# A change to a kernel

A Trainium2 kernel in raw Bass. Each change is traced through the code before it is run; then its result is given, and at the end why.

## The inputs

From the reference program:

~~~python
D_MODEL = 1024
BATCH = 1
SEQ = 256
DEPTH = 2
MEM_LEN = 256
BRANCH_WIDTH = D_MODEL // 2
N_BRANCH = 4
RWKV_HEAD_DIM = 64
RWKV_HEADS = BRANCH_WIDTH // RWKV_HEAD_DIM
RWKV_LORA = 64
RWKV_GN_EPS = 64e-5
MLA_NOPE = 64
MLA_ROPE = 32
MLA_V = 64
MLA_HEADS = BRANCH_WIDTH // MLA_V
MLA_Q_LORA = 3 * D_MODEL // 8
MLA_KV_LORA = D_MODEL // 4
ROPE_THETA = 10000.0
Q_BLOCK = 128
CONV_KERNEL = 31
XATTN_HEADS = 4
XATTN_HEAD_DIM = BRANCH_WIDTH // XATTN_HEADS
DEEPNORM_ALPHA = (2.0 * DEPTH) ** 0.25
DEEPNORM_BETA = (8.0 * DEPTH) ** -0.25
LN_EPS = 1e-5
RMS_EPS = 1e-6
MASK_VALUE = -1e30
RWKV_SHIFT_COLS = 3 * BRANCH_WIDTH + 2 * RWKV_LORA
SPLIT_SIZES = (
    RWKV_SHIFT_COLS, BRANCH_WIDTH,
    MLA_Q_LORA, MLA_KV_LORA, MLA_ROPE, BRANCH_WIDTH,
    2 * BRANCH_WIDTH, BRANCH_WIDTH,
    BRANCH_WIDTH, BRANCH_WIDTH,
    N_BRANCH * D_MODEL,
)
SPLIT_POINTS = tuple(int(s) for s in np.cumsum(SPLIT_SIZES)[:-1])
IN_COLS = int(sum(SPLIT_SIZES))
CTX_LEN = 256
def setup_inputs(seed=0):
    out = dict(first_inputs(seed))
    for name, value in second_inputs(seed + 1).items():
        if name != "x":
            out[name + "_2"] = value
    return out
def setup_inputs(seed=0):
    import zlib
    import numpy as np
    out = dict(_drawn_inputs(seed))
    spreads = {}
    factors = {'mem': 6.805,
     'b_gate': 8.0,
     'rwkv_w2': 8.0,
     'rwkv_a0': 8.0,
     'rwkv_a2': 2.935,
     'rwkv_k_k': 8.0,
     'rwkv_k_a': 8.0,
     'rwkv_lnx_g': 8.0,
     'rwkv_lnx_b': 8.0,
     'mla_q_norm': 8.0,
     'mla_w_uq': 4.362,
     'mla_kv_norm': 8.0,
     'mla_w_ukv': 3.08,
     'conv_b': 8.0,
     'conv_ln_g': 8.0,
     'conv_ln_b': 8.0,
     'xattn_w_mem_kv': 6.552,
     'b_mod_2': 2.957,
     'g_pre_2': 8.0,
     'g_post_2': 8.0,
     'na_rpb_2': 8.0,
     'swa_sink_2': 8.0}
    for name, (base, spread) in spreads.items():
        noise = np.random.default_rng([zlib.crc32(name.encode()), seed]).standard_normal(out[name].shape)
        drawn = base * np.exp(spread * noise) if base else spread * noise
        out[name] = __import__('jax').numpy.asarray(drawn.astype(out[name].dtype))
    for name, factor in factors.items():
        out[name] = (out[name] * factor).astype(out[name].dtype)
    return out
~~~

## The kernel

This version passes the check below. Parts that the changes do not touch are left out, as marked.

~~~python
import math
from contextlib import ExitStack
import numpy as np
import concourse.bass as bass
from concourse import mybir
F32 = mybir.dt.float32
F32R = mybir.dt.float32r
I32 = mybir.dt.int32
ALU = mybir.AluOpType
ACT = mybir.ActivationFunctionType
AX = mybir.AxisListType
P = 128
D = 1024
KD = D // P
T = 256
NT = T // P
DEPTH = 2
W = 512
KW = W // P
HEADS = 8
# ... lines 21 to 25 left out
AT_MEM, AT_LAT, AT_MERGE, AT_WOUT = 24, 32, 68, 92
MODS = 18
# ... lines 28 to 32 left out
U_GR, U_GM, U_GC, U_GX = 32, 36, 40, 44
N_UNITS = 48
# ... lines 35 to 37 left out
for _name, _n in (("mu", 13), ("w0", 4), ("a0", 4), ("k_k", 4), ("k_a", 4), ("r_k", 4), ("lnx_g", 4),
                  ("lnx_b", 4), ("q_norm", 3), ("kv_norm", 2), ("conv_w", 4 * CONV_K), ("conv_b", 4),
                  ("conv_ln_g", 4), ("conv_ln_b", 4), ("b_gate", 32)):
    VEC1[_name] = _at
    _at += _n
# ... lines 43 to 50 stand in the diff
NCON = _at
def constants():
    c = np.zeros((P, NCON), np.float32)
    r = np.arange(P)[:, None]
    k = np.arange(P)[None, :]
    def put(name, a):
        c[:, CON[name]:CON[name] + a.shape[1]] = a
    put("ident", r == k)
    put("ones", np.ones((P, P)))
    put("head_ones", r // 64 == k // 64)
# ... lines 61 to 87 left out
def first_model(nc, io, x_tok, mod, out=None):
    with ExitStack() as ctx:
        def sb(name, shape, dt=F32):
            return ctx.enter_context(nc.sbuf_tensor("m1_" + name, shape, dt))
        con = sb("con", [P, NCON])
        ring = sb("ring", [P, RING, PAN])
        hT = sb("hT", [P, N_UNITS, T])
# ... lines 95 to 108 left out
        bank = ctx.enter_context(nc.psum_tensor("m1_bank", [P, 8, 512], F32))
        def wk(at, n):
            return work[:, at * T:(at + n) * T]
        def units(at, n):
            return wk(at, n).rearrange("p (u t) -> p u t", t=T)
        def c(name, n=P):
            return con[:, CON[name]:CON[name] + n]
        def v(name, i=0, rows=slice(0, P)):
            return vec[rows, VEC1[name] + i:VEC1[name] + i + 1]
        def A(i):
            return bank[:, 2 + i, :]
        ident = c("ident")
# ... lines 121 to 128 left out
        kmT, vmem = units(54, 4), wk(58, 4).rearrange("p (i c) -> p i c", c=W)
        padded = work[:, 62 * T:62 * T + KW * (T + CONV_K - 1)].rearrange("p (c t) -> p c t", c=KW)
        conv = units(67, 4)
        conv_sq = hT[:, U_CV:U_CV + 4, :]
# ... lines 133 to 135 left out
        AR = wk(49, 16).rearrange("p (g i s t) -> p g i s t", g=4, i=2, s=4)
        Bf, Kf = units(65, 4), units(69, 4)
        Btm = hT[:, 14:18, :].rearrange("p u t -> p (u t)").rearrange("p (i c) -> p i c", c=W)
# ... lines 139 to 152 stand in the diff
        yln = wk(0, 8).rearrange("p (i c) -> p i c", c=D)
        s = {n: ctx.enter_context(nc.semaphore("m1_" + n)) for n in (
            "slot0 slot1 slot2 slot3 loaded c_in c_act mrow_in mcol_ps vec_in rows_in x_in out_st panel_used g_full g_free "
# ... lines 156 to 165 stand in the diff
        G_PER = G_MERGE + 16
        SPLITS = 40
# ... lines 168 to 170 left out
        def _(sp):
            sp.dma_start(cosb[:, :].bitcast(I32), io["positions"]).then_inc(s["loaded"], 16)
            sp.dma_start(con[:, :], io["con"]).then_inc(s["loaded"], 16)
# ... lines 174 to 195 left out
        def _(pe):
            mm = nc.tensor.matmul
            def transpose(out, in_):
                return nc.tensor.transpose(out, in_, ident)
            pe.wait_ge(s["loaded"], 32)
            with pe.Fori(0, DEPTH) as l:
# ... lines 202 to 205 left out
                def flush(v):
                    pe.wait_ge(s["mrow_in"], l * MODS + v + 1)
                    for u in range(4):
                        at = (v % 2) * 512 + u * P
# ... lines 210 to 212 left out
                def modulation(panels):
                    for n in range(done[0], done[0] + panels):
                        v, half = n // 2, n % 2
                        w = panel(AT_MOD[n]).rearrange("p (k c) -> p k c", c=512)
                        if half == 0:
                            pe.wait_ge(s["c_act"], 1)
                            pe.wait_ge(s["g_free"], l * G_PER + G_MOD + v + 1)
                        for k in range(4):
                            at = 2 * (4 * half + k)
                            last = mm(bank[0:2, v % 2, :], cact[:, at:at + 2], w[:, k, :],
                                      start=(half == 0 and k == 0), stop=(half == 1 and k == 3))
                        last.then_inc(s["panel_used"], 1)
                        if half == 1 and v:
                            flush(v - 1)
                    done[0] += panels
# ... lines 228 to 234 left out
                def split_panel(c_, out):
                    pe.wait_ge(s["split_in"], l * SPLITS + c_ + 1)
                    w = ws[:, c_ % 3, :, :].rearrange("p h (u k c) -> p h u k c", u=2, k=KD)
                    for u in range(2):
                        for k in range(KD):
                            dst = out[:, u * T:(u + 1) * T]
# ... lines 241 to 320 left out
                for a in range(4):
# ... lines 322 to 327 left out
                    for h in range(nh):
                        out = A(h // 2)[:, (h % 2) * T:(h % 2 + 1) * T]
                        if a < 2:
                            last = mm(out, qf[0:96, h, i * P:(i + 1) * P], kf[0:96, h, :], start=True, stop=True)
# ... lines 332 to 338 stand in the diff
                            last = transpose(A(h // 2)[:, ((h % 2) * 2 + kt) * P:((h % 2) * 2 + kt + 1) * P],
                                             prob[:, h * T + kt * P:h * T + (kt + 1) * P])
# ... lines 341 to 357 left out
                for half, rhs in ((0, rsq[0:64, 0, :]), (1, pm[64:128, M_L, :])):
                    rows = slice(half * 64, half * 64 + 64)
                    for k in range(KW):
                        last = mm(A(2 * half + k // 2)[:, (k % 2) * T:(k % 2 + 1) * T],
                                  lora[rows, k * P:(k + 1) * P], rhs, start=True, stop=True)
                last.then_inc(s["wa_ps"], 1)
                pe.wait_ge(s["o_done"], 4 * l + 4)
                pe.wait_ge(s["ksq_in"], l + 1)
                for k in range(KW):
                    last = mm(A(4 + k // 2)[:, (k % 2) * T:(k % 2 + 1) * T], c("head_ones"), rsq[:, k, :],
                              start=True, stop=True)
                last.then_inc(s["knorm_ps"], 1)
                modulation(10)
# ... lines 371 to 397 stand in the diff
                        mm(A(b + 1), Kf[:, g, i * P:(i + 1) * P], rhs, start=True, stop=True)
                        for par in range(2):
# ... lines 400 to 460 stand in the diff
                pe.wait_ge(s["yn_in"], l + 1)
                for i in range(NT):
                    for k in range(KW):
                        last = transpose(A(4 + k // 2)[:, (k % 2) * T + i * P:(k % 2) * T + (i + 1) * P],
                                         Y[:, i, k * P:(k + 1) * P])
                last.then_inc(s["yt_ps"], 1)
                pe.wait_ge(s["xT_split"], 8 * l + 8)
                for q in range(8):
# ... lines 469 to 473 left out
                    if q == 0:
                        pe.wait_ge(s["rw_done"], l + 1)
                    pe.wait_ge(s["merged"], l * 8 + q + 1)
# ... lines 477 to 481 left out
                pe.wait_ge(s["merged"], 8 * (l + 1) + 1)
# ... lines 483 to 492 left out
        def _(act):
            a_ = nc.scalar.activation
            act.sem_inc(s["g_free"], 2)
# ... lines 496 to 500 left out
            with act.Fori(0, DEPTH) as l:
                def mod_column(v):
                    act.wait_ge(s["mcol_ps"], l * MODS + v + 1)
                    a_(mod[:, bass.ds(l * 144 + 8 * v, 8)], bank[:, v % 2, 0:8], ACT.Copy).then_inc(s["g_free"], 1)
                def modulation(v):
                    act.wait_ge(s["panel_used"], l * PANELS1 + AT_MOD[2 * v + 1] + 1)
                    at = (v % 2) * 512
                    a_(mrow[0:2, at:at + 512], bank[0:2, v % 2, :], ACT.Copy).then_inc(s["mrow_in"], 1)
                    if v:
                        mod_column(v - 1)
# ... lines 511 to 519 left out
                for n in range(4):
                    act.wait_ge(s["xT_ps"], 8 * l + n + 1)
                    i, q = n // 2, n % 2
                    a_(xT[:, 4 * q:4 * q + 4, i * P:(i + 1) * P],
                       A(n).rearrange("p (k t) -> p k t", t=P), ACT.Copy).then_inc(s["xT_sb"], 1)
                act.wait_ge(s["vec_in"], 32 * (l + 1))
                for n in range(24):
# ... lines 527 to 529 left out
                    a_(hT[:, 2 * n:2 * n + 2, :], bank[:, n % 2, :].rearrange("p (u t) -> p u t", t=T),
                       ACT.Copy if n < 16 else ACT.Silu).then_inc(s["g_free"], 1)
                    if 2 * n + 2 == U_CG + 4:
                        act.drain()
                        a_(hT[:, U_CG:U_CG + 4, :], hT[:, U_CG:U_CG + 4, :], ACT.Sigmoid).then_inc(s["conv_sg"], 1)
                act.drain()
                a_(lat_sq, hT[:, U_QL:U_QL + 5, :], ACT.Square).then_inc(s["lat_sq_in"], 1)
                for n in range(2):
                    act.wait_ge(s["panel_used"], l * PANELS1 + 25 + n)
                    a_(kmT[:, 2 * n:2 * n + 2, :], bank[:, n, :].rearrange("p (u t) -> p u t", t=T),
                       ACT.Copy).then_inc(s["g_free"], 1)
                for n in range(2):
                    act.wait_ge(s["panel_used"], l * PANELS1 + 28)
                    a_(vmem[:, n, :], bank[:, n, :], ACT.Copy).then_inc(s["g_free"], 1)
# ... lines 544 to 546 left out
                a_(padded[:, 0, 0:T], A(1)[:, 0:T], ACT.Sqrt, bias=eps5[:, :], scale=1.0 / W).then_inc(s["cstd_in"], 1)
# ... lines 548 to 563 left out
                for n in range(2):
                    act.wait_ge(s["k_ps"], 2 * l + n + 1)
                    for j in range(2):
                        a_(kf[0:64, 4 * n + 2 * j:4 * n + 2 * j + 2, :],
                           A(((5, 0), (1, 2))[n][j])[0:64, :].rearrange("p (h t) -> p h t", t=T), ACT.Copy)
                act.wait_ge(s["panel_used"], l * PANELS1 + AT_LAT + 4)
                for i in range(NT):
                    last = a_(vm[:, i, :], A(3 + i), ACT.Copy)
                last.then_inc(s["v_sb"], 1)
                for a in range(4):
                    nh = 8 if a < 2 else 4
                    sc = 1.0 if a < 2 else 128 ** -0.5
                    act.wait_ge(s["sm_in"], 4 * l + a + 1)
                    for h in range(nh):
                        src = prob[:, h * T:(h + 1) * T] if a < 2 else A(h // 2)[:, (h % 2) * T:(h % 2 + 1) * T]
# ... lines 579 to 592 stand in the diff
                    a_(sw[:, k, :], A(k // 2)[:, (k % 2) * T:(k % 2 + 1) * T], ACT.Sigmoid, bias=v("w0", k))
                for k in range(KW):
                    last = a_(sa[:, k, :], A(2 + k // 2)[:, (k % 2) * T:(k % 2 + 1) * T], ACT.Sigmoid, bias=v("a0", k))
                last.then_inc(s["wa_in"], 1)
                act.wait_ge(s["kk_in"], l + 1)
                a_(rsq, kk, ACT.Square).then_inc(s["ksq_in"], 1)
                act.wait_ge(s["knorm_ps"], l + 1)
# ... lines 600 to 632 stand in the diff
                act.wait_ge(s["ystd_req"], 2 * l + 2)
                a_(small[:, 48:64], small[:, 32:48], ACT.Sqrt, bias=eps_gn[:, :], scale=1.0 / 64).then_inc(s["ystd_in"], 1)
                act.wait_ge(s["yt_ps"], l + 1)
# ... lines 636 to 638 left out
                last.then_inc(s["yaff_in"], 1)
                high(24)
                high(25)
                for q in range(8):
                    for p in range(2):
# ... lines 644 to 646 left out
                        if p == 0:
                            act.wait_ge(s["merged"], l * 8 + q + 1)
# ... lines 649 to 654 left out
                    act.sem_inc(s["sig_in"], 1)
# ... lines 656 to 660 left out
        def _(dve):
# ... lines 662 to 665 left out
            dve.sem_inc(s["merged"], 1)
            dve.sem_inc(s["layer_done"], 1)
# ... lines 668 to 692 left out
            def over_heads(x, n):
                return x.unsqueeze(1).broadcast_to([x.shape[0], n, x.shape[-1]])
            with dve.Fori(0, DEPTH) as l:
                def split_x(n0, ready):
                    for n in range(4):
                        dve.wait_ge(s[ready], 4 * l + n + 1 if ready == "xT_sb" else 8 * l + n0 + n + 1)
                        i, q = n // 2, n % 2
                        at = (slice(0, P), slice(4 * q, 4 * q + 4), slice(i * P, (i + 1) * P))
# ... lines 701 to 745 left out
                for n in range(2):
                    dve.wait_ge(s["q_ps"], 2 * l + n + 1)
                    for j in range(2):
                        b = A(1 + 2 * n + j)
                        hs = slice(4 * n + 2 * j, 4 * n + 2 * j + 2)
# ... lines 751 to 755 left out
                    hs = slice(4 * n, 4 * n + 4)
# ... lines 757 to 759 left out
                for a in range(4):
# ... lines 761 to 782 left out
                    b0, gu = (4, U_GM) if a < 2 else (12, U_GX)
# ... lines 784 to 806 left out
                dve.wait_ge(s["knorm_in"], l + 1)
# ... lines 808 to 831 left out
                V.tensor_tensor(Pn, cum, over_heads(c("scan", T), KW), ALU.mult)
# ... lines 833 to 847 left out
                for half in range(2):
                    rows = slice(64 * half, 64 * half + 64)
                    V.scalar_tensor_tensor(AR[rows, :, :, half, :].rearrange("p g i t -> p (g i) t"),
                                           kk[rows, :, :].rearrange("p g (i t) -> p (g i) t", t=P), -1.0,
                                           Pp[rows, :, :].rearrange("p g (i t) -> p (g i) t", t=P), ALU.mult, ALU.mult)
                    V.tensor_tensor(AR[rows, :, :, 2 + half, :].rearrange("p g i t -> p (g i) t"),
                                    pm[rows, M_R:M_R + 4, :].rearrange("p g (i t) -> p (g i) t", t=P),
# ... lines 855 to 861 stand in the diff
                    V.scalar_tensor_tensor(rsq[:, k, :], pm[:, M_R + k, :], v("r_k", k), k2[:, k, :], ALU.mult, ALU.mult)
                dve.drain()
                dve.sem_inc(s["rk_in"], 1)
                dve.wait_ge(s["bonus_ps"], l + 1)
                for j in range(2):
# ... lines 867 to 873 stand in the diff
                for i in range(NT):
                    for g in range(4):
# ... lines 876 to 928 stand in the diff
                V.tensor_scalar(small[:, 32:48], small[:, 32:48], 1.0 / 64, None, ALU.mult)
                dve.drain()
                V.tensor_tensor(Y3, Y3, small[:, 32:48].unsqueeze(2).broadcast_to([P, 16, 64]), ALU.subtract).then_inc(s["ystd_req"], 1)
                dve.wait_ge(s["ysq_in"], l + 1)
                V.tensor_reduce(small[:, 32:48], Ysq.rearrange("p (h c) -> p h c", c=64), AX.X, ALU.add).then_inc(s["ystd_req"], 1)
                dve.wait_ge(s["ystd_in"], l + 1)
# ... lines 935 to 937 left out
                V.tensor_tensor(Y3, Y3, small[:, 48:64].unsqueeze(2).broadcast_to([P, 16, 64]), ALU.mult).then_inc(s["yn_in"], 1)
                split_x(4, "xT_ps")
                dve.wait_ge(s["yaff_in"], l + 1)
# ... lines 941 to 945 left out
                dve.sem_inc(s["rw_done"], 1)
                with dve.Fori(0, 2) as half:
                    for q in range(4):
                        u4 = q % 2
                        dve.wait_ge(s["sig_in"], l * 8 + half * 4 + q + 1)
                        dve.wait_ge(s["panel_used"], l * PANELS1 + half * 12 + (AT_MERGE + 3 * q + 3))
# ... lines 952 to 957 left out
                        dve.sem_inc(s["merged"], 1)
# ... lines 959 to 975 left out
                dve.sem_inc(s["ln_var"], 1)
# ... lines 977 to 1005 left out
def layout_first(inp):
# ... lines 1007 to 1009 left out
    rows = np.zeros((DEPTH, 2 * D), np.float32)
    splits = np.cumsum([1664, 512, 384, 256, 32, 512, 1024, 512, 512, 512])
    for l in range(DEPTH):
# ... lines 1013 to 1030 left out
        for n in range(4):
            op = panels_of_units(blocks(inp["w_o_branch"][l, n]), 4)
            for h in range(2):
                at = AT_MERGE + 6 * n + 3 * h
# ... lines 1035 to 1045 left out
        rows[l] = np.concatenate([inp["ln_g"][l], inp["ln_b"][l]])
# ... lines 1047 to 1062 left out
F_AQ, F_BQ, F_BQS, F_FU, F_BKS, F_AK, F_BK = 0, 3, 6, 9, 11, 12, 15
CON2 = {}
_at = 0
for _name, _n in (("ident", 128), ("ones", 128), ("cos", 256), ("sin", 256), ("dft_d", 256), ("dft_c", 512),
                  ("dft_s", 512), ("window", 512), ("columns", 512)):
# ... lines 1068 to 1091 left out
    both = lambda a: a.reshape(NT, P, T).transpose(1, 0, 2).reshape(P, NT * T)
# ... lines 1093 to 1099 left out
def second_model(nc, io, x_tok, mod, out):
    with ExitStack() as ctx:
        def sb(name, shape, dt=F32):
            return ctx.enter_context(nc.sbuf_tensor("m2_" + name, shape, dt))
        con = sb("con", [P, NCON2])
# ... lines 1105 to 1112 left out
        rows = sb("rows", [P, 2, D])
# ... lines 1114 to 1118 left out
        with ExitStack() as attention:
            prob = attention.enter_context(nc.sbuf_tensor("m2_prob", [P, 2, 2 * T2], F32))
        hs = sb("hs", [P, 2, 2, T2], F32R)
# ... lines 1122 to 1124 left out
        bank = ctx.enter_context(nc.psum_tensor("m2_bank", [P, 8, 512], F32))
# ... lines 1126 to 1132 left out
        def c(name, n=P, at=0):
            return con[:, CON2[name] + at:CON2[name] + at + n]
        def tok(i):
            return x_tok[:, i, :] if i < NT else ctx_tok[:, i - NT, :]
        ident = c("ident")
# ... lines 1138 to 1230 left out
        def _(pe):
# ... lines 1232 to 1266 left out
            def rows_tile(i, w, w_low, a, a_low, start, stop):
                at = slice(i * P, (i + 1) * P)
# ... lines 1269 to 1315 left out
            for l in range(DEPTH):
# ... lines 1317 to 1327 left out
                for n in range(2):
                    pe.wait_ge(s["split_in"], n0 + 8 + n + 1)
                    w = ws[:, (n0 + n) % 2, :, :].rearrange("p h (k c) -> p h k c", c=512)
                    for i in range(4):
                        at = slice(i * P, (i + 1) * P)
# ... lines 1333 to 1348 left out
                for st in range(streams):
                    for ch in range(2):
                        out_ = bank[:, 4 + st, ch * T:(ch + 1) * T]
# ... lines 1352 to 1359 left out
                def scores(n):
                    _, i, g = ITEMS[n]
                    q0, k0, step = (F_AQ, F_AK, 1) if g < 3 else (F_BQ, F_BK, 0)
# ... lines 1363 to 1427 left out
        def _(act):
# ... lines 1429 to 1481 left out
            for l in range(DEPTH):
# ... lines 1483 to 1504 left out
                def exps(n):
# ... lines 1506 to 1508 left out
                    for h in range(2):
# ... lines 1510 to 1512 left out
                        src = bank[:, 2 * (n % 2) + h, T:T2] if i < NT else bank[:, 2 * (n % 2) + h, 0:T]
                        at = h * T2 + (T if i < NT else 0)
# ... lines 1515 to 1778 left out
~~~

## The check

Each version is built for the chip and then run in the instruction-level simulator with its race detector on. The run must end, and the outputs must be finite and agree with the reference within bounds. A version can fail by a data race, a semaphore race, a deadlock, NaN or inf, wrong values, a read of memory that it has not written, or a refusal by the build. The simulator fills memory that was never written with NaN and refuses most reads of bytes that still belong to an earlier tile.

## Change 1, to the kernel above

~~~diff
--- before.py
+++ after.py
@@ -43,8 +43,8 @@
 NVEC1 = _at
 CON = {}
 _at = 0
-for _name, _n in (("ident", 128), ("ones", 128), ("head_ones", 128), ("lower_T", 128), ("lower_incl_T", 128),
-                  ("diag16", 128), ("diag16_T", 128), ("off16", 128), ("off32", 128), ("scan", 256),
+for _name, _n in (("ident", 128), ("ones", 128), ("head_ones", 128), ("diag16_T", 128), ("lower_T", 128),
+                  ("lower_incl_T", 128), ("diag16", 128), ("off16", 128), ("off32", 128), ("scan", 256),
                   ("causal", 512), ("inv_freq", 1), ("rope_sign", 1)):
     CON[_name] = _at
     _at += _n
@@ -139,14 +139,18 @@
         Ktm = hT[:, 18:22, :].rearrange("p u t -> p (u t)").rearrange("p (i c) -> p i c", c=W)
         Vtm = hT[:, 22:26, :].rearrange("p u t -> p (u t)").rearrange("p (i c) -> p i c", c=W)
         bv = hT[:, 26:30, :]
-        S = hT[:, 30, :].rearrange("p (g v) -> p g v", g=4)
+        S = hT[:, 30:32, :].rearrange("p n (g v) -> p n g v", g=4)
+        X = hT[:, 0:8, :].rearrange("p u t -> p (u t)").rearrange("p (i h s c) -> p i h s c", i=NT, h=HEADS, s=2)
         def mat(at):
             return wk(at, 4).rearrange("p (h t) -> p h t", h=HEADS)
-        ND, NTD, E1, E2, MKT, QbT, QkT, U, Tr, N2, NT2, G = (mat(4 * i) for i in range(12))
-        RV = hT[:, 0:2, :].rearrange("p u t -> p (u t)")
-        SA = hT[:, 2:4, :].rearrange("p u t -> p (u t)")
-        Y = hT[:, 4:8, :].rearrange("p u t -> p (u t)").rearrange("p (i c) -> p i c", c=W)
-        Ysq = hT[:, 8:12, :].rearrange("p u t -> p (u t)")
+        ND, E1, E2, NTD, MKT, QbT, QkT, U, Tr, N2, NT2, G = (mat(4 * i) for i in range(12))
+        def mats(at, n, step=1):
+            return wk(at * 4, (n - 1) * step * 4 + 4).rearrange("p (m h t) -> p m h t", h=HEADS, t=P)[:, ::step, :, :]
+        UX = wk(32, 4).rearrange("p (s h c) -> p s h c", s=2, h=HEADS)
+        UA, UV = wk(32, 2), wk(34, 2)
+        MT = wk(36, 4).rearrange("p (c g k) -> p c g k", c=2, g=4)
+        Y = hT[:, 8:12, :].rearrange("p u t -> p (u t)").rearrange("p (i c) -> p i c", c=W)
+        Ysq = hT[:, 0:4, :].rearrange("p u t -> p (u t)")
         mg = units(56, 8)
         mg_tmp = wk(64, 4).rearrange("p (u t) -> p u t", t=T)
         sgate = units(68, 4)
@@ -156,10 +160,12 @@
             "xT_ps xT_sb xT_split high_in split_in branches_read mem_in conv_h conv_pad conv_sg conv_acc mean_ps cen_in csq_in var_ps "
             "cstd_in cnorm conv_act conv_done lat_sq_in lat_ps lat_std lat_n_in q_ps k_ps v_ps q_sb rope_in v_sb kpe_in "
             "sc_ps sm_in exp_in p_in pt_ps pt_sb o_ps o_done ang_in trig_in mixed tanh_in wa_ps wa_in "
-            "kk_in ksq_in knorm_ps knorm_in rwkv_f tm_ps tm_in rk_in bonus_ps prod_ps prod_in pow_ps pow_in "
-            "rv_ps rv_in sa_ps sa_in y_ps y_in st_ps st_in ysq_in ystd_req ystd_in yn_in yt_ps yaff_in rw_done sig_in proj_ps merged "
+            "kk_in ksq_in knorm_ps knorm_in rwkv_f tm_ps tm_in rk_in bonus_ps prod_ps prod_in pow_ps0 pow_ps1 pow_dve0 pow_dve1 pow_act0 pow_act1 "
+            "rv_ps rv_in mt_ps mt_in zt_ps zt_in y_ps y_in st_ps st_in ysq_in ystd_req ystd_in yn_in yt_ps yaff_in rw_done sig_in proj_ps merged "
             "wout_ps ln_var ln_std layer_done").split()}
         slot = [s["slot0"], s["slot1"], s["slot2"], s["slot3"]]
+        pow_ps, pow_dve, pow_act = ([s[n + "0"], s[n + "1"]] for n in ("pow_ps", "pow_dve", "pow_act"))
+        dve_n, act_n = (8, 9), (6, 5)
         block = ctx.enter_context(nc.Block())
         G_MOD = 28
         G_MERGE = G_MOD + MODS
@@ -332,7 +338,7 @@
                         else:
                             last = mm(out, hT[:, U_XQ + h, i * P:(i + 1) * P], kmT[:, h, :], start=True, stop=True)
                     last.then_inc(s["sc_ps"], 1)
-                    modulation(2)
+                    modulation(3 if a < 2 else 2)
                     pe.wait_ge(s["p_in"], 4 * l + a + 1)
                     for h in range(nh):
                         for kt in range(2):
@@ -371,27 +377,39 @@
                 pe.wait_ge(s["rwkv_f"], l + 1)
                 for n, src in enumerate((Bf, Kf, pm[:, M_V:M_V + 4, :])):
                     if n == 2:
-                        pe.wait_ge(s["tm_in"], 3 * l + 1)
+                        pe.wait_ge(s["tm_in"], 4 * l + 1)
                     for i in range(NT):
                         for k in range(KW):
                             last = transpose(A((2 * n) % 4 + i)[:, k * P:(k + 1) * P], src[:, k, i * P:(i + 1) * P])
                     last.then_inc(s["tm_ps"], 1)
+                pe.wait_ge(s["tm_in"], 4 * l + 2)
                 pe.wait_ge(s["rk_in"], l + 1)
                 for k in range(KW):
                     last = mm(A(4 + k // 2)[:, (k % 2) * T:(k % 2 + 1) * T], c("head_ones"), rsq[:, k, :],
                               start=True, stop=True)
                 last.then_inc(s["bonus_ps"], 1)
-                def per_head(lhsT, rhs, b0):
-                    for h in range(HEADS):
-                        last = mm(A(b0 + h // 4)[:, (h % 4) * P:(h % 4 + 1) * P], lhsT[:, h, :], rhs[:, h, :],
+                for par in range(2):
+                    r = slice(64 * par, 64 * par + 64)
+                    at = CON["ident"] + 64 * par
+                    for i in range(NT):
+                        for g in range(4):
+                            last = nc.tensor.transpose(A(2 + par)[:, (4 * i + g) * 64:(4 * i + g + 1) * 64],
+                                                       AR[r, g, i, par, :], con[r, at:at + 64])
+                last.then_inc(s["tm_ps"], 1)
+                def heads4(q, lhsT, rhs, b):
+                    for h in range(4 * q, 4 * q + 4):
+                        last = mm(A(b)[:, (h % 4) * P:(h % 4 + 1) * P], lhsT[:, h, :], rhs[:, h, :],
                                   start=True, stop=True)
                     return last
-                pe.wait_ge(s["tm_in"], 3 * l + 3)
+                pe.wait_ge(s["tm_in"], 4 * l + 4)
                 for i in range(NT):
+                    k = 2 * l + i
                     pe.wait_ge(s["st_in"], 4 * l + 2 * i + 1)
+                    if i:
+                        pe.wait_ge(s["y_in"], 2 * l + i)
                     for g in range(4):
                         if g >= 2:
-                            pe.wait_ge(s["prod_in"], (2 * l + i) * 4 + g - 1)
+                            pe.wait_ge(s["prod_in"], k * 4 + g - 1)
                         b = 3 * (g % 2)
                         rhs = AR[:, g, i, :, :].rearrange("p s t -> p (s t)")
                         mm(A(b), Bf[:, g, i * P:(i + 1) * P], rhs, start=True, stop=True)
@@ -400,61 +418,94 @@
                             last = mm(A(b + 2)[:, par * P:(par + 1) * P], AR[:, g, i, par, :],
                                       Bf[:, g, i * P:(i + 1) * P], start=True, stop=True)
                         last.then_inc(s["prod_ps"], 1)
+                        if g % 2:
+                            modulation(1)
+                    pe.wait_ge(s["prod_in"], k * 4 + 4)
+                    for q in range(2):
+                        heads4(q, NTD, ND, 3 * q)
+                        heads4(q, ND, NTD, 3 * q + 1).then_inc(pow_ps[q], 1)
+                    for h in range(HEADS):
+                        last = mm(A(5)[:, h * 64:(h + 1) * 64], MKT[:, h, :], Vtm[:, i, h * 64:(h + 1) * 64],
+                                  start=True, stop=True)
+                    last.then_inc(s["rv_ps"], 1)
+                    for q in range(2):
+                        pe.wait_ge(pow_dve[q], k * dve_n[q] + 1)
+                        pe.wait_ge(pow_act[q], k * act_n[q] + 1)
+                        if q:
+                            pe.wait_ge(s["rv_in"], k + 1)
+                        heads4(q, N2, U, 3 * q + 2)
+                        heads4(q, NT2, N2, 3 * q)
+                        heads4(q, N2, NT2, 3 * q + 1).then_inc(pow_ps[q], 1)
+                    for q in range(2):
+                        pe.wait_ge(pow_dve[q], k * dve_n[q] + 2)
+                        pe.wait_ge(pow_act[q], k * act_n[q] + 2)
+                        heads4(q, ND, U, 3 * q + 2)
+                        heads4(q, NTD, ND, 3 * q).then_inc(pow_ps[q], 1)
+                    for q in range(2):
+                        pe.wait_ge(pow_dve[q], k * dve_n[q] + 3)
+                        pe.wait_ge(pow_act[q], k * act_n[q] + 3)
+                        heads4(q, N2, U, 3 * q + 2).then_inc(pow_ps[q], 1)
+                    for level, E in enumerate((E1, E2)):
+                        for q in range(2):
+                            pe.wait_ge(pow_dve[q], k * dve_n[q] + 4 + 2 * level)
+                            for h in range(4 * q, 4 * q + 4):
+                                transpose(A(3 * q)[:, (h % 4) * P:(h % 4 + 1) * P], U[:, h, :])
+                            heads4(q, E, U, 3 * q + 1).then_inc(pow_ps[q], 1)
+                        for q in range(2):
+                            pe.wait_ge(pow_dve[q], k * dve_n[q] + 5 + 2 * level)
+                            pe.wait_ge(pow_act[q], k * act_n[q] + 4 + level)
+                            heads4(q, Tr, G, 3 * q + 2).then_inc(pow_ps[q], 1)
+                    for q in range(2):
+                        pe.wait_ge(pow_dve[q], k * dve_n[q] + 8)
+                        for h in range(4 * q, 4 * q + 4):
+                            last = mm(A(3 * q)[:, (h % 4) * P:(h % 4 + 1) * P], U[:, h, :],
+                                      X[:, i, h, :, :].rearrange("p s c -> p (s c)"), start=True, stop=True)
+                        last.then_inc(pow_ps[q], 1)
                     modulation(1)
-                    pe.wait_ge(s["prod_in"], (2 * l + i) * 4 + 4)
-                    n0 = (2 * l + i) * 6
-                    per_head(NTD, ND, 0)
-                    per_head(ND, NTD, 2).then_inc(s["pow_ps"], 1)
+                    pe.wait_ge(pow_act[0], k * act_n[0] + 6)
+                    pe.wait_ge(pow_dve[1], k * dve_n[1] + 9)
+                    chunks = range(2 if i == 0 else 1)
+                    for g in range(4):
+                        for ch in chunks:
+                            rows = slice(64 * ch, 64 * ch + 64)
+                            last = mm(A(1 + ch)[:, g * P:(g + 1) * P], UA[rows, g * P:(g + 1) * P],
+                                      Btm[rows, i, g * P:(g + 1) * P], start=True, stop=True)
+                    last.then_inc(s["mt_ps"], 1)
+                    for h in range(HEADS):
+                        at = slice(h * 64, (h + 1) * 64)
+                        last = mm(A(0)[64 * (h % 2):64 * (h % 2) + 64, (h // 2) * P:(h // 2 + 1) * P], UA[:, at], QbT[:, h, :],
+                                  start=True, stop=True)
+                    last.then_inc(s["zt_ps"], 1)
+                    for ch in chunks:
+                        rows = slice(64 * ch, 64 * ch + 64)
+                        for h in range(HEADS):
+                            at = slice(h * 64, (h + 1) * 64)
+                            out_ = A(4 + ch)[64 * (h % 2):64 * (h % 2) + 64, (h // 2) * 64:(h // 2 + 1) * 64]
+                            mm(out_, Btm[rows, i, at], UV[rows, at], start=h < 2, stop=False, skip_group_check=True)
+                            mm(out_, Ktm[rows, i, at], Vtm[rows, i, at], start=False, stop=False, skip_group_check=True)
+                    for h in range(HEADS):
+                        at = slice(h * 64, (h + 1) * 64)
+                        mm(A(3)[:, at], QkT[:, h, :], Vtm[:, i, at], start=h == 0, stop=False, skip_group_check=True)
+                        mm(A(3)[:, at], QbT[:, h, :], UV[:, at], start=False, stop=False, skip_group_check=True)
                     modulation(1)
-                    pe.wait_ge(s["pow_in"], n0 + 1)
-                    per_head(N2, U, 4)
-                    per_head(NT2, N2, 0)
-                    per_head(N2, NT2, 2).then_inc(s["pow_ps"], 1)
-                    modulation(1)
-                    pe.wait_ge(s["pow_in"], n0 + 2)
-                    per_head(ND, U, 4)
-                    per_head(NTD, ND, 0).then_inc(s["pow_ps"], 1)
-                    modulation(1)
-                    pe.wait_ge(s["pow_in"], n0 + 3)
-                    per_head(N2, U, 4).then_inc(s["pow_ps"], 1)
-                    for level, E in enumerate((E1, E2)):
-                        pe.wait_ge(s["pow_in"], n0 + 4 + level)
+                    pe.wait_ge(s["mt_in"], k + 1)
+                    for ch in range(2):
+                        n1 = 2 * i + ch
+                        rows = slice(64 * ch, 64 * ch + 64)
+                        pe.wait_ge(s["st_in"], 4 * l + n1 + 1)
+                        if n1 < 3:
+                            for g in range(4):
+                                mm(A(4 + ch)[:, g * 64:(g + 1) * 64], MT[:, ch, g, :], S[:, n1 % 2, g, :],
+                                   start=False, stop=False, skip_group_check=True)
+                            mm(A(4 + ch)[:, 0:T], ident, S[:, n1 % 2, :, :].rearrange("p g v -> p (g v)"),
+                               start=False, stop=True, skip_group_check=True).then_inc(s["st_ps"], 1)
+                        if ch == 0:
+                            pe.wait_ge(s["zt_in"], k + 1)
                         for h in range(HEADS):
-                            transpose(A(h // 4)[:, (h % 4) * P:(h % 4 + 1) * P], U[:, h, :])
-                        per_head(E, U, 2).then_inc(s["pow_ps"], 1)
-                        pe.wait_ge(s["rv_in"], (2 * l + i) * 4 + level + 1)
-                        per_head(Tr, G, 4).then_inc(s["pow_ps"], 1)
-                    modulation(1)
-                    pe.wait_ge(s["pow_in"], n0 + 6)
-                    for half in range(2):
-                        rows = slice(64 * half, 64 * half + 64)
-                        n1 = 4 * l + 2 * i + half
-                        pe.wait_ge(s["st_in"], n1 + 1)
-                        for h in range(HEADS):
-                            out = A(0)[:, h * 64:(h + 1) * 64]
-                            mm(out, AR[:, h // 2, i, h % 2, :], S[:, h // 2, :], start=True, stop=False)
-                            last = mm(out, MKT[:, h, :], Vtm[:, i, h * 64:(h + 1) * 64], start=False, stop=True)
-                        last.then_inc(s["rv_ps"], 1)
-                        pe.wait_ge(s["rv_in"], (2 * l + i) * 4 + 2 + half + 1)
-                        for h in range(HEADS):
-                            last = mm(A(1)[:, h * 64:(h + 1) * 64], U[:, h, :], RV[:, h * 64:(h + 1) * 64],
-                                      start=True, stop=True)
-                        last.then_inc(s["sa_ps"], 1)
-                        pe.wait_ge(s["sa_in"], n1 + 1)
-                        for g in range(4):
-                            out = A(3)[:, g * P:(g + 1) * P]
-                            mm(out, Btm[rows, i, g * P:(g + 1) * P], SA[rows, g * P:(g + 1) * P],
-                               start=True, stop=False)
-                            last = mm(out, Ktm[rows, i, g * P:(g + 1) * P], Vtm[rows, i, g * P:(g + 1) * P],
-                                      start=False, stop=True)
-                        last.then_inc(s["st_ps"], 1)
-                        for h in range(HEADS):
-                            out = A(2)[:, h * 64:(h + 1) * 64]
-                            mm(out, AR[:, h // 2, i, 2 + h % 2, :], S[:, h // 2, :], start=True, stop=False)
-                            mm(out, QbT[:, h, :], SA[:, h * 64:(h + 1) * 64], start=False, stop=False)
-                            last = mm(out, QkT[:, h, :], Vtm[:, i, h * 64:(h + 1) * 64], start=False, stop=True)
-                        last.then_inc(s["y_ps"], 1)
-                        pe.wait_ge(s["y_in"], n1 + 1)
+                            last = mm(A(3)[rows, h * 64:(h + 1) * 64], AR[:, h // 2, i, 2 + h % 2, rows], S[:, n1 % 2, h // 2, :],
+                                      start=False, stop=True, skip_group_check=True)
+                    last.then_inc(s["y_ps"], 1)
+                pe.wait_ge(s["y_in"], 2 * l + 2)
                 flush(MODS - 1)
                 pe.wait_ge(s["ystd_req"], 2 * l + 1)
                 transpose_x()
@@ -579,14 +630,15 @@
                         last = a_(prob[:, h * T:(h + 1) * T], src, ACT.Exp, bias=small[:, h:h + 1], scale=sc,
                                   accum_out=small[:, 8 + h:9 + h])
                     last.then_inc(s["exp_in"], 1)
-                    modulation(2 + a)
+                    for piece in ((2,), (3, 4), (5,), (6,))[a]:
+                        modulation(piece)
                     act.wait_ge(s["pt_ps"], 4 * l + a + 1)
                     for b in range(nh // 2):
                         last = a_(probT[:, 4 * b:4 * b + 4, :], A(b).rearrange("p (b q) -> p b q", q=P), ACT.Copy)
                     last.then_inc(s["pt_sb"], 1)
                 act.wait_ge(s["mixed"], l + 1)
                 a_(rsq[0:64, 0, :], pm[0:64, M_L, :], ACT.Tanh).then_inc(s["tanh_in"], 1)
-                for piece in range(6, 8):
+                for piece in range(7, 9):
                     modulation(piece)
                 act.wait_ge(s["wa_ps"], l + 1)
                 for k in range(KW):
@@ -600,33 +652,44 @@
                 for j in range(2):
                     last = a_(rsq[:, 2 * j:2 * j + 2, :], A(4 + j).rearrange("p (u t) -> p u t", t=T), ACT.Sqrt)
                 last.then_inc(s["knorm_in"], 1)
-                for piece in range(8, 13):
+                for piece in range(9, 14):
                     modulation(piece)
                 for n, dst in enumerate((Btm, Ktm, Vtm)):
-                    act.wait_ge(s["tm_ps"], 3 * l + n + 1)
+                    act.wait_ge(s["tm_ps"], 4 * l + n + 1)
                     for i in range(NT):
                         last = a_(dst[:, i, :], A((2 * n) % 4 + i), ACT.Copy)
                     last.then_inc(s["tm_in"], 1)
+                act.wait_ge(s["tm_ps"], 4 * l + 4)
+                for par in range(2):
+                    last = a_(X[:, :, par::2, 0, :], A(2 + par).rearrange("p (i g c) -> p i g c", i=NT, g=4), ACT.Copy)
+                last.then_inc(s["tm_in"], 1)
+                def four(x):
+                    return x.rearrange("p (h t) -> p h t", t=P)
                 for i in range(NT):
-                    for piece in ((13, 14), (15, 16))[i]:
-                        modulation(piece)
+                    k = 2 * l + i
+                    modulation(14 + 2 * i)
+                    hs = [slice(4 * q, 4 * q + 4) for q in range(2)]
+                    for q in range(2):
+                        act.wait_ge(pow_ps[q], k * 9 + 1)
+                        a_(NT2[:, hs[q], :], four(A(3 * q + 1)), ACT.Copy).then_inc(pow_act[q], 1)
+                    act.wait_ge(s["rv_ps"], k + 1)
+                    a_(X[:, i, :, 1, :], A(5).rearrange("p (h c) -> p h c", c=64), ACT.Copy).then_inc(s["rv_in"], 1)
+                    for q in range(2):
+                        act.wait_ge(pow_ps[q], k * 9 + 2)
+                        a_(mats(0, 2, 3)[:, :, hs[q], :], bank[:, 2 + 3 * q:4 + 3 * q, :].rearrange("p b (h t) -> p b h t", t=P),
+                           ACT.Copy).then_inc(pow_act[q], 1)
+                    for q in range(2):
+                        act.wait_ge(pow_ps[q], k * 9 + 3)
+                        a_(N2[:, hs[q], :], four(A(3 * q)), ACT.Copy).then_inc(pow_act[q], 1)
                     for level in range(2):
-                        act.wait_ge(s["pow_ps"], (2 * l + i) * 8 + 5 + 2 * level)
-                        for j in range(2):
-                            a_(Tr[:, 4 * j:4 * j + 4, :], A(j).rearrange("p (h t) -> p h t", t=P), ACT.Copy)
-                            last = a_(G[:, 4 * j:4 * j + 4, :], A(2 + j).rearrange("p (h t) -> p h t", t=P), ACT.Copy)
-                        last.then_inc(s["rv_in"], 1)
-                        if (i, level) == (1, 1):
-                            modulation(MODS - 1)
-                    for half in range(2):
-                        n1 = 4 * l + 2 * i + half
-                        act.wait_ge(s["rv_ps"], n1 + 1)
-                        a_(RV, A(0), ACT.Copy).then_inc(s["rv_in"], 1)
-                        act.wait_ge(s["sa_ps"], n1 + 1)
-                        a_(SA, A(1), ACT.Copy).then_inc(s["sa_in"], 1)
-                        act.wait_ge(s["y_ps"], n1 + 1)
-                        rows = slice(64 * half, 64 * half + 64)
-                        a_(Y[rows, i, :], A(2)[rows, :], ACT.Copy).then_inc(s["y_in"], 1)
+                        for q in range(2):
+                            act.wait_ge(pow_ps[q], k * 9 + 5 + 2 * level)
+                            a_(Tr[:, hs[q], :], four(A(3 * q)), ACT.Copy).then_inc(pow_act[q], 1)
+                    act.wait_ge(pow_ps[0], k * 9 + 9)
+                    a_(UX[:, :, 0:4, :], A(0).rearrange("p (h s c) -> p s h c", h=4, s=2), ACT.Copy).then_inc(pow_act[0], 1)
+                    modulation(15 + 2 * i)
+                    act.wait_ge(s["y_ps"], k + 1)
+                    a_(Y[:, i, :], A(3), ACT.Copy).then_inc(s["y_in"], 1)
                 mod_column(MODS - 1)
                 act.wait_ge(s["ystd_req"], 2 * l + 1)
                 a_(Ysq, Y[:, :, :].rearrange("p i c -> p (i c)"), ACT.Square).then_inc(s["ysq_in"], 1)
@@ -855,7 +918,7 @@
                                     Pi[rows, :, :].rearrange("p g (i t) -> p (g i) t", t=P), ALU.mult)
                 Pend = small[:, 96:112].rearrange("p (g c) -> p g c", g=4)
                 V.tensor_copy(Pend, Pi[:, :, :].rearrange("p g (c t) -> p g c t", t=CHUNK)[:, :, :, CHUNK - 1])
-                V.memset(S, 0.0)
+                V.memset(S[:, 0, :, :], 0.0)
                 dve.drain()
                 dve.sem_inc(s["rwkv_f"], 1)
                 for k in range(KW):
@@ -867,7 +930,7 @@
                     V.tensor_tensor(bv[:, 2 * j:2 * j + 2, :], A(4 + j).rearrange("p (u t) -> p u t", t=T),
                                     pm[:, M_V + 2 * j:M_V + 2 * j + 2, :], ALU.mult)
                 dve.drain()
-                dve.wait_ge(s["tm_in"], 3 * l + 3)
+                dve.wait_ge(s["tm_in"], 4 * l + 3)
                 dve.sem_inc(s["st_in"], 1)
                 def four(x):
                     return x.rearrange("p (h t) -> p h t", t=P)
@@ -876,53 +939,52 @@
                         dve.wait_ge(s["prod_ps"], (2 * l + i) * 4 + g + 1)
                         b = 3 * (g % 2)
                         hs = slice(2 * g, 2 * g + 2)
-                        for dst, src, m in (
-                                (QbT, A(b)[:, 256:512], "lower_incl_T"),
-                                (MKT, A(b + 1)[:, 0:256], "lower_T"), (QkT, A(b + 1)[:, 256:512], "lower_incl_T"),
-                                (NTD, A(b)[:, 0:256], "diag16_T"), (ND, A(b + 2)[:, 0:256], "diag16"),
-                                (E1, A(b + 2)[:, 0:256], "off16"), (E2, A(b + 2)[:, 0:256], "off32")):
-                            V.tensor_tensor(dst[:, hs, :], four(src), over_heads(c(m), 2), ALU.mult)
+                        def masked(at, n, src, m):
+                            V.tensor_tensor(mats(at, n)[:, :, hs, :], src.broadcast_to([P, n, 2, P]),
+                                            c(m[0], len(m) * P).rearrange("p (m t) -> p m t", t=P).unsqueeze(2).broadcast_to([P, n, 2, P]),
+                                            ALU.mult)
+                        pair = bank[:, 2 + b:4 + b, :].rearrange("p b (s h t) -> p b s h t", s=2, h=2)
+                        masked(3, 2, pair[:, :, 0, :, :], ("diag16_T", "lower_T"))
+                        masked(5, 2, pair[:, :, 1, :, :], ("lower_incl_T",))
+                        masked(0, 3, A(b + 2)[:, 0:256].rearrange("p (m h t) -> p m h t", m=1, h=2), ("diag16", "off16", "off32"))
                         dve.drain()
                         V.tensor_tensor(U[:, hs, :], NTD[:, hs, :], over_heads(ident, 2), ALU.add).then_inc(s["prod_in"], 1)
-                    dve.drain()
-                    n0, m0 = (2 * l + i) * 8, (2 * l + i) * 6
-                    def copy(dst, b):
-                        for j in range(2):
-                            last = V.tensor_copy(dst[:, 4 * j:4 * j + 4, :], four(A(b + j)))
-                        return last
-                    def add_u(b):
-                        for j in range(2):
-                            last = V.tensor_tensor(U[:, 4 * j:4 * j + 4, :], four(A(b + j)), U[:, 4 * j:4 * j + 4, :], ALU.add)
-                        return last
-                    dve.wait_ge(s["pow_ps"], n0 + 1)
-                    copy(N2, 0)
-                    copy(NT2, 2).then_inc(s["pow_in"], 1)
-                    dve.wait_ge(s["pow_ps"], n0 + 2)
+                    k = 2 * l + i
+                    hs = [slice(4 * q, 4 * q + 4) for q in range(2)]
+                    def add_u(step):
+                        for q in range(2):
+                            dve.wait_ge(pow_ps[q], k * 9 + step)
+                            V.tensor_tensor(U[:, hs[q], :], four(A(3 * q + 2)), U[:, hs[q], :], ALU.add)\
+                                .then_inc(pow_dve[q], 1)
+                    for q in range(2):
+                        dve.wait_ge(pow_ps[q], k * 9 + 1)
+                        V.tensor_copy(N2[:, hs[q], :], four(A(3 * q))).then_inc(pow_dve[q], 1)
+                    add_u(2)
+                    add_u(3)
                     add_u(4)
-                    copy(ND, 0)
-                    copy(NTD, 2).then_inc(s["pow_in"], 1)
-                    dve.drain()
-                    dve.wait_ge(s["pow_ps"], n0 + 3)
-                    add_u(4)
-                    copy(N2, 0).then_inc(s["pow_in"], 1)
-                    for step in range(3):
-                        dve.drain()
-                        dve.wait_ge(s["pow_ps"], n0 + (4, 6, 8)[step])
-                        add_u(4).then_inc(s["pow_in"], 1)
-                    for half in range(2):
-                        n1 = 4 * l + 2 * i + half
-                        dve.wait_ge(s["st_ps"], n1 + 1)
-                        dve.wait_ge(s["y_ps"], n1 + 1)
-                        st = A(3).rearrange("p (g v) -> p g v", v=P)
-                        for par in range(2):
-                            rows = slice(64 * par, 64 * par + 64)
-                            V.tensor_tensor(S[rows, :, :], st[rows, :, 64 * par:64 * par + 64], S[rows, :, :], ALU.add)
-                        dve.drain()
-                        V.tensor_tensor(S, S, Pend[:, :, 2 * i + half:2 * i + half + 1].broadcast_to([P, 4, 64]), ALU.mult)
-                        dve.drain()
-                        if not (i == 1 and half == 1):
-                            dve.sem_inc(s["st_in"], 1)
-                dve.wait_ge(s["y_in"], 4 * l + 4)
+                    for level in range(2):
+                        for q in range(2):
+                            dve.wait_ge(pow_ps[q], k * 9 + 5 + 2 * level)
+                            V.tensor_copy(G[:, hs[q], :], four(A(3 * q + 1))).then_inc(pow_dve[q], 1)
+                        add_u(6 + 2 * level)
+                    dve.wait_ge(pow_ps[1], k * 9 + 9)
+                    V.tensor_copy(UX[:, :, 4:8, :], A(3).rearrange("p (h s c) -> p s h c", h=4, s=2)).then_inc(pow_dve[1], 1)
+                    dve.wait_ge(s["mt_ps"], k + 1)
+                    for ch in range(2 if i == 0 else 1):
+                        last = V.tensor_tensor(MT[:, ch, :, :], four(A(1 + ch)), over_heads(c("head_ones"), 4), ALU.mult)
+                    last.then_inc(s["mt_in"], 1)
+                    dve.wait_ge(s["zt_ps"], k + 1)
+                    for par in range(2):
+                        rows = slice(64 * par, 64 * par + 64)
+                        last = V.tensor_tensor(AR[rows, :, i, 2 + par, :], four(A(0)[rows, :]), AR[rows, :, i, 2 + par, :], ALU.add)
+                    last.then_inc(s["zt_in"], 1)
+                    for ch in range(2):
+                        n1 = 2 * i + ch
+                        if n1 < 3:
+                            dve.wait_ge(s["st_ps"], 3 * l + n1 + 1)
+                            V.tensor_tensor(S[:, (n1 + 1) % 2, :, :], A(4 + ch)[:, 0:T].rearrange("p (g v) -> p g v", g=4),
+                                            Pend[:, :, n1:n1 + 1].broadcast_to([P, 4, 64]), ALU.mult).then_inc(s["st_in"], 1)
+                dve.wait_ge(s["y_in"], 2 * l + 2)
                 Y3 = Y[:, :, :].rearrange("p i (h c) -> p (i h) c", c=64)
                 V.tensor_reduce(small[:, 32:48], Y3, AX.X, ALU.add)
                 dve.drain()
~~~

### Trace

1. Hunks in order.
   - CON reorders `diag16_T`.
   - Views: S gets two slots (hT 30:32), new X (hT 0:8), Y at hT 8:12, Ysq at 0:4, mats permuted, UX on Tr, MT on N2.
   - Semaphores: pow_* split by q; mt and zt added, sa removed.
   - PE: modulation(3) for a<2; AR transposes into A(2), A(3); the power chain per half; new state and output products.
   - ACT: modulation pieces moved, X copies, new chain copies.
   - DVE: memset of S slot 0, merged mask ops, the chain, MT, AR and S updates.

2. Tables. The needed runs are `("diag16_T", "lower_T")` and `("diag16", "off16", "off32")`. The new order is ones, head_ones, diag16_T, lower_T, lower_incl_T, diag16, off16, off32, so both runs are adjacent. `put` goes by name. `masked(3, 2)` reaches mats 3 and 4 = NTD, MKT from the low halves of banks b, b+1. `masked(5, 2)` reaches QbT, QkT from the high halves. `masked(0, 3)` reaches ND, E1, E2. Each operand has three free dims and one PSUM input, and values match the old list.

3. Overlays. X needs 2·8·2·64 = 2048 columns = 8 units. UX is 2·8·64 = 1024 and MT is 2·4·128 = 1024, both one mat. The g loop still writes only mats 0 to 7, the same span as before. Could X be written while DVE still needs hT 0:8? ACT writes X's first half after `tm_ps` 4l+4, which PE posts after `rk_in`, hence after the `rsq` work that reads k2. That closes it.

4. tm counts: three posts plus one for AR, each side 4 per layer. A(2), A(3) last held Ktm; PE waits `tm_in` 4l+2 before overwriting. For par=1, `AR[64:128, ...]` meets `con[64:128, ident+64:+64]`, a 64×64 identity on the same rows. The two row tiles write different banks, so the Trainium skill's PSUM page rule on row tiles in one bank is met.

5. Modulation panels. Old PE from attention on: 8+10+10 = 28. New: 3+3+2+2 = 10, then 10, then 4 per i = 8, again 28. The old ACT pieces (2 to 5, then 6, 7, then 8 to 12) imply four panels before attention. New: a=0 gives v2 and half of v3. Does v3 half 0 deadlock at a=0? It needs `g_free` from mod_column(1), inside ACT modulation(2), which needs v2's panels and flush(1), both already issued by PE. The exps need only scores already posted. At a=1, v4 half 0 needs mod_column(2) inside modulation(3), whose panel PE has just finished. At i=0, v14 ends at g=3 and ACT modulation(14) takes it; v15 half 0 needs mod_column(13), inside modulation(14). v15 half 1 precedes modulation(15). For i=1, v16 and v17 run the same way, then flush(17). No cycle.

6. pow counts. `pow_ps[q]` per i: square, step 2, step 3, step 4, two per level, final = 9. DVE: N2 1, adds 2, 3, 4, G 5, add 6, G 7, add 8, and UX 9 for q=1: (8, 9). ACT: NT2, ND/NTD, N2, Tr, Tr, and UX for q=0: (6, 5). Trips k=0 and k=3: PE's last wait for q=1 is 9 and 36, both the running totals.

7. Banks in the chain. A(3q) at step 2 was read by the DVE N2 copy (dve 1), A(3q+1) by ACT (act 1). A(5) carries rv, and q=1 waits `rv_in` k+1 before writing it. At step 3 the ACT copy of banks 2+3q, 3+3q is covered by act 2. Level 0 overwrites A(3q) after act 3. Level 1's A(3q), A(3q+1) are covered by act 4 and dve 5. The final product into A(3q) follows act 5. Every reuse has a wait.

8. The `dve.drain()` after the g loop is gone. Does `add_u(2)` read stale U? The VectorE page says same-engine read-after-write needs a semaphore. U's write increments `prod_in`, PE waits k*4+4, then posts step 2, which DVE waits for. Later adds pass through `pow_dve`, PE, `pow_ps`. Closed.

9. UX over Tr: ACT writes after `pow_ps[0]` 9, after both halves of Tr, G in PE order. MT over N2: N2's last PE read is step 4. PE reads UA after act[0] 6 and dve[1] 9. In the next i, Tr and N2 are rewritten only after later `pow_ps` posts.

10. State. `start=h<2` clears partitions 0-63, then 64-127 of bank A(4+ch); heads 2 to 7 find clear bits and overwrite, then Ktm adds, then MT and ident add over all rows. By the PSUM page's zero-region rule this is a correct shared group. A(3): h=0 clears the bank on all quadrants, the rest overwrite, QbT and AR add.

11. Algebra. Old SA = U^T(A·S + M·V); new UA·S + UV. B^T·UA·S equals MT^T·S with MT = UA^T·B masked to its head blocks. QbT^T·UA·S is moved into AR as UA^T·QbT, rows of one parity only, so the other rows of AR keep their values. Chunks: the old code used QbT over all 128 rows with SA recomputed per half, which needs block-diagonal masks, so UA and UV hold for both chunks at once.

12. State counts. st_in: 1 + 3 = 4 per layer; PE waits 4l+n1+1, up to 4l+4, posted after n1=2. st_ps is 3 per layer and DVE waits 3l+n1+1. DVE writes slot (n1+1)%2 after st_ps; PE's Y reads of that slot belong to n1−1, earlier in PE order. Slot 1 is first read at n1=1, after its write at n1=0. For i=1 only ch=0 makes MT and A(4), and n1=3 uses neither.

13. Before i=1's g loop: A(0) via zt_in, A(1), A(2) via mt_in, A(3) via y_in 2l+1, A(4), A(5) via st_in 4l+3. The AR update waits zt_ps, after all g loop reads of that i. Ysq over X follows the last X read through y_ps. All ordered.

14. Forecast: no fault emerges. The riskiest new access is the group in A(4+ch), begun at two partition halves and read by DVE into the other S slot; `start=h<2` and `st_ps` close it. Residual risk lies in left-out layout lines and rounding of the reassociated product.

Verdict before the run: it passes the check (chance of passing: 85 in 100).

### Result

The version passed the check. It also gave the right result on a Trainium2 chip.

## Why change 1 passed

A near version failed with a data race:

~~~text
PsumBankConflict: PSUM bank conflict (core 0): Activation READ(m1_bank) and the earlier DVE READ(m1_bank) both use PSUM bank 2, partitions 0-31, and nothing orders them: the earlier instruction is DVE instruction #313 and engine Activation is only synchronized with DVE instructions through #311.
Prior Instruction I-5434 : DVE TensorCopy wait:S[m1_pow_ps0]>=R[DVE_tmp_5431] out=[dt.float32@m1_work_set+8704:[[18688, 128], [1, 256]]] in=[dt.float32@m1_bank_set+1088:[[4096, 128], [128, 4], [1, 64]]]  update:S[m1_pow_dve0]++1
[cut]
~~~

From that version to this one (the hunks that bear on the fault; 4 others are left out):

~~~diff
--- before.py
+++ after.py
@@ -166,4 +166,5 @@
         slot = [s["slot0"], s["slot1"], s["slot2"], s["slot3"]]
         pow_ps, pow_dve, pow_act = ([s[n + "0"], s[n + "1"]] for n in ("pow_ps", "pow_dve", "pow_act"))
+        dve_n, act_n = (8, 9), (6, 5)
         block = ctx.enter_context(nc.Block())
         G_MOD = 28
@@ -462,7 +463,6 @@
                         last.then_inc(pow_ps[q], 1)
                     modulation(1)
-                    for q in range(2):
-                        pe.wait_ge(pow_dve[q], k * 9 + 9)
-                        pe.wait_ge(pow_act[q], k * 6 + 6)
+                    pe.wait_ge(pow_act[0], k * act_n[0] + 6)
+                    pe.wait_ge(pow_dve[1], k * dve_n[1] + 9)
                     chunks = range(2 if i == 0 else 1)
                     for g in range(4):
@@ -686,8 +686,6 @@
                             act.wait_ge(pow_ps[q], k * 9 + 5 + 2 * level)
                             a_(Tr[:, hs[q], :], four(A(3 * q)), ACT.Copy).then_inc(pow_act[q], 1)
-                    for q in range(2):
-                        act.wait_ge(pow_ps[q], k * 9 + 9)
-                        a_(UX[:, 0, hs[q], :], A(3 * q).rearrange("p (h s c) -> p h s c", h=4, s=2)[:, :, 0, :],
-                           ACT.Copy).then_inc(pow_act[q], 1)
+                    act.wait_ge(pow_ps[0], k * 9 + 9)
+                    a_(UX[:, :, 0:4, :], A(0).rearrange("p (h s c) -> p s h c", h=4, s=2), ACT.Copy).then_inc(pow_act[0], 1)
                     modulation(15 + 2 * i)
                     act.wait_ge(s["y_ps"], k + 1)
@@ -970,8 +968,6 @@
                             V.tensor_copy(G[:, hs[q], :], four(A(3 * q + 1))).then_inc(pow_dve[q], 1)
                         add_u(6 + 2 * level)
-                    for q in range(2):
-                        dve.wait_ge(pow_ps[q], k * 9 + 9)
-                        V.tensor_copy(UX[:, 1, hs[q], :], A(3 * q).rearrange("p (h s c) -> p h s c", h=4, s=2)[:, :, 1, :])\
-                            .then_inc(pow_dve[q], 1)
+                    dve.wait_ge(pow_ps[1], k * 9 + 9)
+                    V.tensor_copy(UX[:, :, 4:8, :], A(3).rearrange("p (h s c) -> p s h c", h=4, s=2)).then_inc(pow_dve[1], 1)
                     dve.wait_ge(s["mt_ps"], k + 1)
                     for ch in range(2 if i == 0 else 1):
~~~

The easiest place to break was the evacuation of the last chain product. It fills A(0) and A(3), and each head's 128 columns hold a 64-column UA part and a 64-column UV part, which invites one engine per part.

The near version did that. ACT copied `[:, :, 0, :]` and DVE copied `[:, :, 1, :]` of the same `A(3 * q)`, both after `pow_ps[q]` reached k*9+9, with no wait between them.

The message names I-5434: input offset 1088 = 2·512 + 64 is bank 2, the second part. Output offset 8704 = 32·256 + 512 is the UV half of UX. The Activation instruction's operands are cut; it is likely the UX copy for q = 0.

The deciding rule is in the message and in the Trainium skill's PSUM page: two engines may not access one bank and quadrant together, reads included, even on disjoint columns.

Here ACT alone reads A(0) with `UX[:, :, 0:4, :]` and DVE alone reads A(3) with `UX[:, :, 4:8, :]`. The totals become `dve_n, act_n = (8, 9), (6, 5)`, and PE waits `pow_act[0]` at 6 and `pow_dve[1]` at 9 before it overwrites A(0) or A(3) or reads UX.

Earlier chain stages also give ACT and DVE different banks, such as Tr from A(3q) and G from A(3q+1).

The trace in hindsight. The forecast was right. One count, in step 5, is incomplete; Step 6 recounts correctly: nine `pow_ps` posts per half, DVE totals 8 and 9, ACT totals 6 and 5, and 36 as the last q=1 wait at k=3. Step 5's 28 counts only the printed `modulation` calls: `MODS = 18` makes 36 panels, and with four before attention 32 must follow. ACT's two pieces before `wa_ps` (6 and 7, now 7 and 8) imply four more panels in the left-out PE lines. These four are the same in both versions, so the old and new totals still agree. The gap is in step 7: it tests each bank against its next PE write, never ACT's read against DVE's read of one bank, which is the fault the near version had. Step 14 ranked the A(4+ch) group as the riskiest access instead. Step 3 leans on where k2 lies, which is left out. The pass settles the doubts over left-out layout lines and rounding for the tested inputs.

To carry over. When a PSUM evacuation is split between ScalarE and VectorE after one shared semaphore value, check that the split is by bank (or quadrant) and not by columns, since two reads of one bank and quadrant also collide; then recount each engine's semaphore total per trip.
